# A change to a kernel

A Trainium2 kernel in Tile. Each change is traced through the code before it is run; then its result is given, and at the end why.

## The inputs

From the reference program:

~~~python
D_MODEL = 2048
BATCH = 1
SEQ = 512
DEPTH = 1
POOL_WINDOWS = (2, 4, 8, 16)
N_POOL_GROUPS = len(POOL_WINDOWS)
POOL_GROUP_WIDTH = D_MODEL // 8
POOL_WIDTH = N_POOL_GROUPS * POOL_GROUP_WIDTH
HEAD_DIM = 128
N_HEADS = D_MODEL // (2 * HEAD_DIM)
ATTN_WIDTH = N_HEADS * HEAD_DIM
Q_BLOCK = 128
N_BRANCHES = 2
BRANCH_WIDTH = POOL_WIDTH
IN_WIDTH = POOL_WIDTH + 3 * ATTN_WIDTH + N_HEADS
N_EXPERTS = 16
N_EXPERT_GROUPS = 4
EXPERTS_PER_GROUP = N_EXPERTS // N_EXPERT_GROUPS
TOP_K = 2
D_EXPERT = D_MODEL // 2
DISPATCH_BLOCK = 128
N_MOD = 6
EPS = 1e-6
kernel_name = "hybrid_pool_fox_grouped_moe_adaln"
_drawn_inputs = setup_inputs
def setup_inputs(seed: int = 0) -> dict:
    key = jax.random.key(seed)
    ks = jax.random.split(key, 20)
    nrm = jax.random.normal
    D = D_MODEL
    return {
        "x": nrm(ks[0], (BATCH, SEQ, D), jnp.float32),
        "c": nrm(ks[1], (BATCH, D), jnp.float32),
        "w_ada": nrm(ks[2], (DEPTH, D, N_MOD * D), jnp.float32) * (0.5 * D ** -0.5),
        "b_ada": 0.01 * nrm(ks[3], (DEPTH, N_MOD * D), jnp.float32),
        "norm_mix": 1.0 + 0.1 * nrm(ks[4], (DEPTH, D), jnp.float32),
        "norm_moe": 1.0 + 0.1 * nrm(ks[5], (DEPTH, D), jnp.float32),
        "w_in": nrm(ks[6], (DEPTH, D, IN_WIDTH), jnp.float32) * D ** -0.5,
        "b_forget": 3.0 + 0.5 * nrm(ks[7], (DEPTH, N_HEADS), jnp.float32),
        "w_pool": nrm(ks[8], (DEPTH, N_POOL_GROUPS, POOL_GROUP_WIDTH, POOL_GROUP_WIDTH), jnp.float32) * POOL_GROUP_WIDTH ** -0.5,
        "pool_scale": 1.0 + 0.1 * nrm(ks[9], (DEPTH, POOL_WIDTH), jnp.float32),
        "w_branch": nrm(ks[10], (DEPTH, N_BRANCHES, BRANCH_WIDTH, D), jnp.float32) * BRANCH_WIDTH ** -0.5,
        "w_gate": nrm(ks[11], (DEPTH, D, N_BRANCHES * D), jnp.float32) * D ** -0.5,
        "b_gate": 0.01 * nrm(ks[12], (DEPTH, N_BRANCHES * D), jnp.float32),
        "w_out": nrm(ks[13], (DEPTH, D, D), jnp.float32) * D ** -0.5,
        "w_router": nrm(ks[14], (D, N_EXPERTS), jnp.float32) * D ** -0.5,
        "b_router": 0.01 * nrm(ks[15], (N_EXPERTS,), jnp.float32),
        "w_exp_gate": nrm(ks[16], (DEPTH, N_EXPERTS, D, D_EXPERT), jnp.float32) * D ** -0.5,
        "w_exp_up": nrm(ks[17], (DEPTH, N_EXPERTS, D, D_EXPERT), jnp.float32) * D ** -0.5,
        "w_exp_down": nrm(ks[18], (DEPTH, N_EXPERTS, D_EXPERT, D), jnp.float32) * D_EXPERT ** -0.5,
        "norm_final": 1.0 + 0.1 * nrm(ks[19], (D,), jnp.float32),
    }
def setup_inputs(seed=0):
    import zlib
    import numpy as np
    out = dict(_drawn_inputs(seed))
    spreads = {}
    factors = {'b_ada': 2.71, 'b_gate': 46.703, 'pool_scale': 2.769}
    for name, (base, spread) in spreads.items():
        noise = np.random.default_rng([zlib.crc32(name.encode()), seed]).standard_normal(out[name].shape)
        drawn = base * np.exp(spread * noise) if base else spread * noise
        out[name] = __import__('jax').numpy.asarray(drawn.astype(out[name].dtype))
    for name, factor in factors.items():
        out[name] = (out[name] * factor).astype(out[name].dtype)
    return out
~~~

## The kernel

This version passes the check below. Parts that the changes do not touch are left out, as marked.

~~~python
import math
from contextlib import ExitStack
import concourse.bass as bass
import concourse.tile as tile
from concourse import mybir
from concourse._compat import with_exitstack
from concourse.masks import make_identity
F32 = mybir.dt.float32
F32R = mybir.dt.float32r
BF16 = mybir.dt.bfloat16
I32 = mybir.dt.int32
AF = mybir.ActivationFunctionType
ALU = mybir.AluOpType
AX = mybir.AxisListType
PSUM = bass.MemoryType.PSUM
P = 128
D = 2048
T = 512
NB = T // P
KD = D // P
H = 8
E = 16
FE = 1024
IN_W = 4104
MOD_W = 6 * D
EPS = 1e-6
BIG = 1e30
class Raw:
    def __init__(self, load, users):
        self.load, self.users, self.tile = load, users, None
# ... lines 31 to 37 stand in the diff
    def products():
        while late:
            late.pop(0)()
        it = waiting.pop(0)
        for f in it.before:
            f()
        it.mm()
# ... lines 45 to 64 stand in the diff
                products()
    while waiting:
        products()
    while late:
        late.pop(0)()
class Banks:
    def __init__(self, tiles):
        self.tiles = tiles
    def __getitem__(self, index):
        rows, cols = index
        start = cols.start or 0
        stop = 512 * len(self.tiles) if cols.stop is None else cols.stop
        n = start // 512
        assert start < stop <= 512 * (n + 1)
        return self.tiles[n][rows, start - 512 * n:stop - 512 * n]
@with_exitstack
def trunk_kernel(ctx: ExitStack, tc: tile.TileContext, x, c, w_ada, b_ada, norm_mix, norm_moe, w_in,
                 b_forget, w_pool, pool_scale, w_branch, w_gate, b_gate, w_out, w_router, b_router,
                 w_exp_gate, w_exp_up, w_exp_down, norm_final, out, dbg=None):
    nc = tc.nc
    pe, act, dve, gp, sp = nc.tensor, nc.scalar, nc.vector, nc.gpsimd, nc.sync
    ctx.enter_context(tc.manual_schedule())
    x2d = x.rearrange("b t d -> (b t) d")
    out2d = out.rearrange("b t d -> (b t) d")
    wada = w_ada.rearrange("l k m -> (l k) m")
    win = w_in.rearrange("l k m -> (l k) m")
    wgate = w_gate.rearrange("l k m -> (l k) m")
    wout = w_out.rearrange("l k m -> (l k) m")
    zrows = tc.dram_tile([T, D], F32, name="zrows")
    acc = tc.dram_tile([T, D], F32, name="acc")
    modd = tc.dram_tile([4, KD, P], F32, name="modd")
    glob = ctx.enter_context(tc.tile_pool(name="glob", bufs=1, side="left"))
# ... lines 97 to 105 left out
    cact = glob.tile([P, KD], F32, name="cact")
    aT = glob.tile([P, KD], F32, name="aT")
    aM = glob.tile([P, KD], F32, name="aM")
    rstd = glob.tile([P, NB], F32, name="rstd")
    ssq2 = glob.tile([P, NB * 8], F32, name="ssq2")
    wr = glob.tile([P, KD, E], F32, name="wr")
# ... lines 112 to 118 left out
    brow = glob.tile([P, E], F32, name="brow")
    act.dma_start(brow, bass.AP(tensor=b_router.tensor, offset=b_router.offset, ap=[[0, P], [1, E]]))
# ... lines 121 to 124 left out
    before = glob.tile([P, 16], F32, name="before")
    gp.iota(before, pattern=[[-1, 4], [1, 4]], base=0, channel_multiplier=0, allow_small_or_imprecise_dtypes=True)
    dve.tensor_scalar(before, before, 0.5, None, op0=ALU.is_gt)
# ... lines 128 to 136 left out
    cst = glob.tile([P, E], F32, name="cst")
# ... lines 138 to 142 left out
    hpool = h_stack.enter_context(tc.tile_pool(name="hpool", bufs=1, side="left"))
    hh = hpool.tile([P, KD, T], F32R, name="hh")
    hl = hpool.tile([P, KD, T], F32R, name="hl")
    ring = {}
    def open_ring(name, raws, splits):
        if ring:
            ring.pop("stack").close()
        stack = ctx.enter_context(ExitStack())
        ring["pool"] = stack.enter_context(tc.tile_pool(name=name, bufs=1, side="left", reuse_waits="tile"))
        ring.update(stack=stack, raws=raws, splits=splits)
    open_ring("ringA", 4, 3)
    ps_stack = ctx.enter_context(ExitStack())
    psB = ps_stack.enter_context(tc.tile_pool(name="psB", bufs=1, space=PSUM))
# ... lines 156 to 159 left out
    def raw_tile():
        return ring["pool"].tile([P, 2048], F32, name="raw", tag="raw", bufs=ring["raws"])
    def split_tiles(raw, n):
        hi = ring["pool"].tile([P, 1024], F32R, name="whi", tag="whi", bufs=ring["splits"])
        lo = ring["pool"].tile([P, 1024], F32R, name="wlo", tag="wlo", bufs=ring["splits"])
# ... lines 165 to 172 left out
    apool = a_stack.enter_context(tc.tile_pool(name="apool", bufs=1, side="right"))
# ... lines 174 to 187 left out
    xt = [apool.tile([P, D], F32, name=f"xt{b}") for b in range(NB)]
    xnT = apool.tile([P, KD, T], F32, name="xnT")
    sq = apool.tile([P, 1024], F32, name="sq")
    ssq = apool.tile([P, 2 * NB], F32, name="ssq")
    def newton_rstd(r, s, tmp):
        dve.tensor_scalar(s, s, 1.0 / D, EPS, op0=ALU.mult, op1=ALU.add)
# ... lines 194 to 207 left out
    for b in range(NB):
        for hf in range(2):
            xh = xt[b][:, hf * 1024:(hf + 1) * 1024]
            dve.tensor_scalar(xh, xh, rstd[:, b:b + 1], None, op0=ALU.mult)
            pt = pair((2 * b + hf) % 3)
            for k in range(8):
                pe.transpose(pt[:, k * P:(k + 1) * P], xh[:, k * P:(k + 1) * P], ident)
# ... lines 215 to 221 left out
    def ada_a_item(g, q):
        def load():
            r = raw_tile()
            rv = r.rearrange("p (k s c) -> p k s c", k=4, s=2)
            for s in range(2):
                sp.dma_start(rv[:, :, s, :],
                             wada[q * 512:(q + 1) * 512, s * D + g * GW:s * D + (g + 1) * GW].rearrange(
                                 "(k p) c -> p k c", p=P))
            return r
        raw = Raw(load, 1)
        def split():
            r = raw.tile.rearrange("p (k m) -> p k m", k=4)
            if q == 0:
                adacc[g] = apool.tile([P, 512], F32, name="adacc", tag="adacc", bufs=2)
# ... lines 236 to 249 left out
    def ada_a_fin1(g):
        def split():
# ... lines 252 to 254 left out
            a = adacc.pop(g)
            k0 = 2 * g
            for s in range(2):
                for kk in range(2):
                    i = 2 * s + kk
                    cols = slice(s * GW + kk * P, s * GW + (kk + 1) * P)
                    for k in range(KP, KD):
# ... lines 262 to 269 left out
            for k in (k0, k0 + 1):
                h32[k] = apool.tile([P, T], F32, name="h32", tag="h32", bufs=2)
# ... lines 272 to 277 left out
    def ada_a_fin2(g):
        def split():
            for k in (2 * g, 2 * g + 1):
                dve.tensor_tensor(hl[:, k, :], h32.pop(k), hh[:, k, :].bitcast(F32), ALU.subtract)
        return Item(None, split, None)
    FIRST = [(0, 0), (1, 0), (0, 1), (1, 1), (0, 2), (1, 2), (0, 3)]
    def win_a_items(g):
        def load():
            r = raw_tile()
            rows = win[g * 256:(g + 1) * 256, :].rearrange("(k p) c -> p k c", p=P)
            r2 = r.rearrange("p (k c) -> p k c", k=2)
            sp.dma_start(r2[:, :, 0:512], rows[:, :, 1024:1536])
            sp.dma_start(r2[:, :, 512:896], rows[:, :, 2048:2432])
            return r
        raw = Raw(load, 2)
        def item(kk):
# ... lines 294 to 296 left out
                cell["w"] = split_tiles(raw.tile[:, kk * 1024:(kk + 1) * 1024], 896)
            def mm():
                hi, lo = cell["w"]
                if k == 0:
                    st["accp"] = [pair(0), pair(1), pair(2)] + st["accp"]
                for i, (isk, h) in enumerate(FIRST):
                    o = st["accp"][i // 2][:, (i % 2) * 512:(i % 2) * 512 + 512]
                    w0 = isk * 512 + h * P
                    mm3(o, hi[:, w0:w0 + P], lo[:, w0:w0 + P], hh[:, k, :], hl[:, k, :], k == 0,
                        k == KD - 1)
            return [Item(raw, split), Item(None, mm)]
        return item(0) + item(1)
    wa = {g: win_a_items(g) for g in range(8)}
    a_items = []
    for g in range(7):
        a_items += [ada_a_item(g, 0)]
        if g > 1:
            a_items += [wa[g - 2][0]]
        a_items += [ada_a_item(g, 1)]
        if g > 1:
            a_items += [wa[g - 2][2]]
        if g > 0:
            a_items += [ada_a_fin1(g - 1)]
        if g > 1:
            a_items += [wa[g - 2][1], wa[g - 2][3]]
        a_items += [ada_a_item(g, 2)]
        if g > 0:
            a_items += [ada_a_fin2(g - 1)]
        a_items += [ada_a_item(g, 3)]
# ... lines 326 to 332 stand in the diff
    am_stack = ctx.enter_context(ExitStack())
    ampool = am_stack.enter_context(tc.tile_pool(name="ampool", bufs=1, side="right", reuse_waits="tile"))
    bh = ampool.tile([P, H, T], F32R, name="bh")
    bl = ampool.tile([P, H, T], F32R, name="bl")
    fpool = am_stack.enter_context(tc.tile_pool(name="fpool", bufs=1, side="right", reuse_waits="tile"))
    fa = fpool.tile([P, 8192], F32, name="fa")
    vt = fa[:, 0:4096].rearrange("p (b c) -> p b c", b=NB)
    prob = fa[:, 4096:5376]
    probT = fa[:, 5376:6656]
    lfa, lfb = fa[:, 6656:6688], fa[:, 6688:6720]
    bfrow = fa[:, 6720:6728]
    srow = fa[:, 6728:6744]
    triones = fa[:, 6784:7296]
    merged = fa.rearrange("p (n t) -> p n t", n=KD)
    UP = 16
    UW = T + UP
    fb = fpool.tile([P, 4 * 2 * UW], F32, name="fb")
    uall = fb.rearrange("p (g j t) -> p g j t", g=4, j=2)
    ft_stack = ctx.enter_context(ExitStack())
    ftpool = ft_stack.enter_context(tc.tile_pool(name="ftpool", bufs=1, side="left", reuse_waits="tile"))
    ft2 = ftpool.tile([40, T], F32R, name="ft2")
    nsel = ftpool.tile([40, H, P], F32R, name="nsel")
    cmask = ftpool.tile([P, P], BF16, name="cmask")
    identb = ftpool.tile([P, P], BF16, name="identb")
    gp.memset(triones, 1.0)
    gp.affine_select(triones[:, 0:P], triones[:, 0:P], pattern=[[1, P]], compare_op=ALU.is_ge, fill=0.0,
                     base=0, channel_multiplier=-1)
    gp.memset(cmask, 0.0)
    gp.affine_select(cmask, cmask, pattern=[[-1, P]], compare_op=ALU.is_ge, fill=-BIG, base=0,
# ... lines 362 to 399 left out
    def pair_items(w, col0, mh, ml, post, nk=KD, products=feature_major):
        items, cell = [], {}
        for q in range(nk // 8):
            def load(q=q):
                r = raw_tile()
                sp.dma_start(r.rearrange("p (k c) -> p k c", c=256),
                             w[q * 1024:(q + 1) * 1024, col0:col0 + 256].rearrange("(k p) c -> p k c", p=P))
                return r
            raw = Raw(load, 2)
            for hf in range(2):
                def split(raw=raw, hf=hf, q=q):
                    cell[q, hf] = split_tiles(raw.tile[:, hf * 1024:(hf + 1) * 1024], 1024)
                def mm(hf=hf, q=q):
                    if q == 0 and hf == 0:
                        cell["ps"] = next_pair()
                    hi, lo = cell.pop((q, hf))
                    products(cell["ps"], q * 8 + hf * 4, hi, lo, [0, 256, 512, 768], mh, ml, nk)
                items.append(Item(raw, split, mm))
        items[-1].after.append(lambda: post(cell["ps"]))
        return items
    def v_items():
        items = []
        for cg in range(3):
            cell = {}
            c0 = 3072 + 344 * cg
            for q in range(4):
                def load(q=q, c0=c0):
                    r = raw_tile()
                    sp.dma_start(r[:, 0:4 * 344].rearrange("p (k c) -> p k c", c=344),
                                 win[q * 512:(q + 1) * 512, c0:c0 + 344].rearrange("(k p) c -> p k c", p=P))
                    return r
                raw = Raw(load, 2)
                for hf in range(2):
                    def split(raw=raw, hf=hf, q=q, cell=cell):
                        cell[q, hf] = split_tiles(raw.tile[:, hf * 688:(hf + 1) * 688], 688)
                    def mm(hf=hf, q=q, cell=cell, cg=cg):
                        if q == 0 and hf == 0:
                            cell["ps"] = [next_pair(), next_pair()]
                        hi, lo = cell.pop((q, hf))
                        for b in range(NB):
                            o = cell["ps"][b // 2][:, (b % 2) * 512:(b % 2) * 512 + 344]
                            for kk in range(2):
# ... lines 442 to 446 left out
                                pe.matmul(o, lhsT=sl, rhs=hi[:, ws], start=False, stop=k == KD - 1)
                    items.append(Item(raw, split, mm))
# ... lines 449 to 455 left out
            items[-1].after.append(post)
        return items
# ... lines 458 to 472 left out
    def att_scores(h):
        p2, p3 = pair(2), pair(3)
        at = [p2[:, 896:1024], p3[:, 0:256], p2[:, 512:896], p2[:, 0:512]]
        cell = att[h] = {"p2": p2, "p3": p3}
        q, k = qk_slot(h, 0), qk_slot(h, 1)
        for i in (3, 2, 1, 0):
            n = (i + 1) * P
            pe.matmul(at[i], lhsT=q[:, i * P:(i + 1) * P], rhs=k[:, 0:n], start=True, stop=False)
            pe.matmul(at[i], lhsT=nsel[:, h, :], rhs=ft2[:, 0:n], start=False, stop=False)
            pe.matmul(at[i][:, i * P:n], lhsT=identb, rhs=cmask, start=False, stop=True)
        for i in (3, 2, 1, 0):
# ... lines 484 to 486 left out
            dve.tensor_reduce(nm, at[i], axis=AX.X, op=ALU.max, negate=True)
            act.activation(pr, at[i], AF.Exp, bias=nm, accum_out=sm)
# ... lines 489 to 504 left out
    def att_values(h):
        o = att.pop(h)["p3"][:, 512:1024]
# ... lines 507 to 511 left out
    def put_first(pairs):
        for i, (isk, h) in enumerate(FIRST):
            if i // 2 in pairs:
                put_qk(h, isk, st["accp"][i // 2][:, (i % 2) * 512:(i % 2) * 512 + 512])
    items = v_items()
    items[0].before.append(lambda: put_first((0, 1)))
    items[1].before.append(lambda: put_first((2, 3)))
    items[3].after.append(mixer_consts)
    items[-1].after.append(forget)
    items[-1].after.append(lambda: rot.update(ids=[0, 1], i=0))
    def k3_items():
        out_, cell = [], {}
        def load():
            r = raw_tile()
            sp.dma_start(r.rearrange("p (k c) -> p k c", c=P),
                         win[:, 2048 + 384:2048 + 512].rearrange("(k p) c -> p k c", p=P))
            return r
        raw = Raw(load, 2)
        for hf in range(2):
            def split(hf=hf):
                cell[hf] = split_tiles(raw.tile[:, hf * 1024:(hf + 1) * 1024], 1024)
            def mm(hf=hf):
# ... lines 534 to 536 left out
                for kk in range(8):
                    k = hf * 8 + kk
                    ws = slice(kk * P, (kk + 1) * P)
                    mm3(cell["ps"][:, 0:T], hi[:, ws], lo[:, ws], hh[:, k, :], hl[:, k, :], k == 0, k == KD - 1)
# ... lines 541 to 583 left out
    def pool_items():
        def load():
            r = raw_tile()
            sp.dma_start(r.rearrange("p (q c) -> p q c", c=256),
                         w_pool.rearrange("l g (k p) c -> p (l g k) c", p=P))
            return r
        raw = Raw(load, 4)
# ... lines 591 to 607 left out
    def open_g():
        ft_stack.close()
        gp_["pool"] = g_stack.enter_context(tc.tile_pool(name="gpool", bufs=1, side="left", reuse_waits="tile"))
    def ada_b_items(vi, hf):
        cell, out_ = {}, []
        c0 = vi * D + hf * 1024
        for q in range(8):
            def load(q=q):
                r = raw_tile()
                sp.dma_start(r.rearrange("p (k c) -> p k c", k=2),
                             wada[q * 256:(q + 1) * 256, c0:c0 + 1024].rearrange("(k p) c -> p k c", p=P))
                return r
            raw = Raw(load, 1)
            def split(q=q, raw=raw):
                if q == 0:
                    cell["a"] = gp_["pool"].tile([P, 1024], F32, name="acc", tag="acc", bufs=2)
# ... lines 624 to 642 left out
    def mod_rows():
        ps = bank(6)
        rows = gp_["pool"].tile([P, 1024], F32, name="acc", tag="acc", bufs=2)[0:KD, 0:512]
        for i, v in enumerate((shiftM, gateM, gateA, aM)):
            pe.transpose(ps[0:KD, i * P:(i + 1) * P], v, ident)
        dve.tensor_copy(rows, ps[0:KD, :])
        sp.dma_start(modd.rearrange("s k p -> k s p"), rows.rearrange("k (s p) -> k s p", p=P))
    def branch_items(br, p):
        cell = {}
        def gate_post(ps):
            cell["g"] = g = gp_["pool"].tile([P, 2 * T], F32, name="gS", tag="gS", bufs=2)
            for j in range(2):
                n = br * KD + 2 * p + j
# ... lines 656 to 664 left out
        return (pair_items(wgate, br * D + p * 256, hh, hl, gate_post),
# ... lines 666 to 670 left out
    for br in (1, 0):
        for p in range(8):
            gi, yi = branch_items(br, p)
            if br == 1 and p < 4:
                for it, f in zip(gi + yi, pool_windows(p)):
                    it.after.append(f)
# ... lines 677 to 679 left out
            if br == 0 and p == 7:
                for n in range(KD):
                    it = gi[-1] if n < 5 else yi[0] if n < 10 else yi[1]
                    it.after.append(lambda n=n: split_merged(n))
# ... lines 684 to 690 left out
    items += main
    pool_steps = range(pool_at, pool_at + 7)
    ns = slot = 0
    for i, it in enumerate(gates):
        items.append(it)
        if i in pool_steps:
            continue
        while ns < len(side) and (ns < slot * len(side) / (len(gates) - 15)
                                  or i + 1 in pool_steps and side[ns - 1] is None):
            if side[ns] is not None:
                items.append(side[ns])
# ... lines 702 to 705 left out
    b3, c_ = {}, {}
    lg_pair = {}
    def open_b3():
        am_stack.close()
        g_stack.close()
        b3["pool"] = b3_stack.enter_context(tc.tile_pool(name="b3pool", bufs=1, side="left", reuse_waits="tile"))
        rot.update(ids=[0, 1], i=0)
        lg_pair["t"] = pair(3)
        c_["pool"] = c_stack.enter_context(tc.tile_pool(name="cpool", bufs=1, side="right", reuse_waits="tile"))
        c_["sh"] = c_["pool"].tile([P, D], F32, name="shrow")
        c_["gm"] = c_["pool"].tile([P, D], F32, name="gmrow")
        for i, n in enumerate(("sh", "gm")):
            m = modd[i:i + 1].rearrange("s k p -> s (k p)")
            sp.dma_start(c_[n], m.to_broadcast([P, D]))
    def shift_logits():
        w3 = b3["pool"].tile([P, KD, E], F32, name="wshift")
        dve.tensor_tensor(w3, wr, shiftM[:, :, None].to_broadcast([P, KD, E]), ALU.mult)
        wsum = b3["pool"].tile([P, E], F32, name="wsum")
        dve.tensor_reduce(wsum, w3.rearrange("p k e -> p e k"), axis=AX.X, op=ALU.add)
        b3["wsum"] = wsum
    def shift_sum():
        pe.matmul(lg_pair["t"][:, 0:E], lhsT=ones, rhs=b3["wsum"], start=True, stop=True)
        dve.tensor_copy(cst, lg_pair["t"][:, 0:E])
    def b3_tile(name, n=1024):
        return b3["pool"].tile([P, n], F32, name=name, tag=name, bufs=1)
    def out_items(p):
# ... lines 732 to 757 left out
                for b in range(NB):
                    pe.transpose(ps[:, j * T + b * P:j * T + (b + 1) * P],
                                 cell["z"][:, b * 256 + j * P:b * 256 + (j + 1) * P], ident)
                act.activation(zT[:, j * T:(j + 1) * T], ps.tiles[j], AF.Copy)
            cell["zT"] = zT
        def logits():
            lg = lg_pair["t"][:, 512:512 + NB * E]
            for j in range(2):
                k = 2 * p + j
                for b in range(NB):
                    pe.matmul(lg[:, b * E:(b + 1) * E], lhsT=cell["zT"][:, j * T + b * P:j * T + (b + 1) * P],
                              rhs=wr[:, k, :], start=k == 0 and b == 0, stop=k == KD - 1,
                              skip_group_check=True)
        it = pair_items(wout, p * 256, hh, hl, post, products=token_major)
        return it, x_load, z_turn, logits
    outs = [out_items(p) for p in range(8)]
    b3_items = []
    for p in range(8):
        it = outs[p][0]
        if p == 0:
            gates[-1].after += [open_b3, outs[0][1]]
        else:
            it[1].after.append(outs[p - 1][2])
            it[2].after.append(outs[p - 1][3])
            it[1].after.append(outs[p][1])
        b3_items += it
    b3_items[0].after.append(shift_logits)
    b3_items[2].after.append(shift_sum)
    NCR, LSC, LEAD = 8, 2, 4
# ... lines 787 to 794 stand in the diff
        return [c_tile(f"{n}{e % 2}", [P, KD, P], F32R) for n in ("xh", "xl")]
    def x_rows(n, i):
        return c_tile(f"{n}{i}", [P, KD, P], F32R).rearrange("p k s -> p (k s)").bitcast(F32)
    def g_rows():
        t = c_tile("glr", [P, 2 * FE])
        return t[:, 0:FE], t[:, FE:]
    def g_parts():
        t = c_tile("glp", [P, 2, 8, P], F32R)
        return t[:, 0], t[:, 1]
    def w_parts(i):
        return [c_tile(f"{n}{i}", [P, 2048], F32R) for n in ("chi", "clo")]
    c_["splits"] = 0
    def csplit(raw, pieces=1, eng=dve):
        hi, lo = w_parts(c_["splits"] % (LSC + 1))
        c_["splits"] += 1
        n = 2048 // pieces
        for o in range(0, 2048, n):
            act.activation(hi[:, o:o + n], raw[:, o:o + n], AF.Copy)
            eng.tensor_tensor(lo[:, o:o + n], raw[:, o:o + n], hi[:, o:o + n].bitcast(F32), ALU.subtract)
        return hi, lo
    xs, gs, sets = {}, {}, {}
    def cset(e):
        return Banks([bank(4 * (e % 2) + n) for n in range(4)])
    def rows3(ps, sh, sl, hi, lo, first, last, order=(0, 1, 2, 3)):
        parts = [(sh, hi), (sh, lo), (sl, hi)]
        steps = [(n, i) for n in order for i in range(3)] if last else [(n, i) for i in range(3) for n in order]
        for n, i in steps:
            rows, w = parts[i]
            pe.matmul(ps.tiles[n], lhsT=rows, rhs=w[:, n * 512:(n + 1) * 512], start=first and i == 0,
# ... lines 824 to 831 stand in the diff
        raw = Raw(load, 1)
        def split():
            cell["w"] = csplit(raw.tile, eng=gp if e == 0 and k == 0 else dve)
        def mm():
            if k == 0:
                sets[e] = cset(e)
            xh, xl = xs[e]
            rows3(sets[e], xh[:, k, :], xl[:, k, :], *cell.pop("w"), k == 0, k == KD - 1, (0, 2, 1, 3))
# ... lines 840 to 847 stand in the diff
        def split():
            cell["w"] = csplit(raw.tile, 2 if e == E - 1 and k > 5 else 1)
        def mm():
            if k == 0:
                sets[e] = cset(e)
            gh, gl = gs[e]
            rows3(sets[e], gh[:, k, :], gl[:, k, :], *cell.pop("w"), k == 0, k == 7)
        return Item(raw, split, mm)
    def slot_rows(tensor, e, to):
        gp.indirect_dma_start(out=to, out_offset=None, in_=tensor[:],
                              in_offset=bass.IndirectOffsetOnAxis(ap=r_["dest"][:, e:e + 1], axis=0),
                              bounds_check=T - 1, oob_is_err=False)
    def gather(e):
        g = xs[e] = c_tile("G", [P, D]) if e else xs[0]
        slot_rows(zrows, e, g)
    def prep_rows(e, g, q):
        qs = slice(q * 512, (q + 1) * 512)
        dve.scalar_tensor_tensor(g[:, qs], g[:, qs], r_["tab"][:, e, 0:1], c_["sh"][:, qs], op0=ALU.mult, op1=ALU.add)
    turns = {}
    def prep_turn(e, q):
        if q == 0:
            xh, xl = x_parts(e)
            turns[e] = xs[e], cset(max(e, 1))
            xs[e] = (xh, xl)
        (g, ps), (xh, xl) = turns[e], xs[e]
        qs = slice(q * 512, (q + 1) * 512)
        fh, fl = (t.rearrange("p k s -> p (k s)")[:, qs] for t in (xh, xl))
        for k in range(4 * q, 4 * q + 4):
# ... lines 876 to 878 left out
    def glu(e):
        s1, s2 = g_rows()
# ... lines 881 to 896 left out
    def weigh(e):
        y = c_tile("y", [P, D])
        for q in range(4):
            qs = slice(q * 512, (q + 1) * 512)
            dve.scalar_tensor_tensor(y[:, qs], sets[e].tiles[q], r_["tab"][:, e, 1:2], c_["gm"][:, qs], op0=ALU.mult,
# ... lines 902 to 908 left out
    def norm_load(b):
        fin[b] = t = c_tile("y", [P, D]) if b == 2 else x_rows(*{0: ("xh", 0), 1: ("xl", 0), 3: ("xl", 1)}[b])
        sp.dma_start(t, acc[b * P:(b + 1) * P, :])
    def norm_square(b):
        if b == 0:
            fin["ssq"] = c_tile("ns", [P, 2 * NB])
        for q in range(2):
            act.activation(g_rows()[0], fin[b][:, q * FE:(q + 1) * FE], AF.Square,
                           accum_out=fin["ssq"][:, 2 * b + q:2 * b + q + 1])
        gp.tensor_mul(fin[b], fin[b], c_["nf"])
    def norm_rstd(b0, b1):
        s1, r, t1 = (c_tile(n, [P, b1 - b0], F32, 2) for n in ("n1", "nr", "nt"))
# ... lines 921 to 931 left out
    def gather_last():
        xs["last"] = c_tile("G", [P, D])
        slot_rows(acc, E - 1, xs["last"])
    def finish():
        e, g = E - 1, xs["last"]
        y = x_rows("xh", 1)
        ssq, s1, r1, t1 = (c_tile(n, [P, w]) for n, w in (("es", 4), ("e1", 1), ("er", 1), ("et", 1)))
        for q in range(4):
            qs = slice(q * 512, (q + 1) * 512)
            dve.scalar_tensor_tensor(y[:, qs], sets[e].tiles[q], r_["tab"][:, e, 1:2], c_["gm"][:, qs], op0=ALU.mult,
# ... lines 942 to 944 left out
            if q == 0:
                norm_store(3)
            if q < 2:
                gp.tensor_mul(y[:, qs], y[:, qs], c_["nf"][:, qs])
        dve.tensor_reduce(s1, ssq, axis=AX.X, op=ALU.add)
        newton_rstd(r1, s1, t1)
        act.activation(y[:, 0:FE], y[:, 0:FE], AF.Copy, scale=r1)
        dve.scalar_tensor_tensor(y[:, FE:], y[:, FE:], r1, c_["nf"][:, FE:], op0=ALU.mult, op1=ALU.mult)
        gp.indirect_dma_start(out=out2d, out_offset=bass.IndirectOffsetOnAxis(ap=r_["dest"][:, e:e + 1], axis=0),
                              in_=y, in_offset=None, bounds_check=T - 1, oob_is_err=False)
    r_ = {}
    gu = {e: [gu_item(e, k) for k in range(KD)] for e in range(E)}
    dn = {e: [d_item(e, k) for k in range(8)] for e in range(E)}
    c_items = gu[0][:]
    for e in range(E):
        nxt = gu.get(e + 1, [])
        c_items += nxt[:LEAD] + dn[e] + nxt[LEAD:]
        if nxt:
            gu[e][15].after.append(lambda e=e: glu(e))
            nxt[LEAD - 3].after.append(lambda e=e: glu_turn(e))
        else:
            gu[e][15].now += [lambda e=e: glu(e), lambda e=e: glu_turn(e)]
        if e + 1 < E:
            dn[e][7].after.append(lambda e=e: put_out(e))
    dn[14][7].after.append(gather_last)
    gu[15][9].after += [lambda b=b: norm_load(b) for b in range(3)]
    gu[15][15].after.append(lambda: norm_load(3))
    gu[15][15].after += [lambda: norm_square(0), lambda: norm_square(1), lambda: norm_rstd(0, 2)]
# ... lines 973 to 986 stand in the diff
        return
    b3_stack.close()
    ring.pop("stack").close()
    h_stack.close()
    kept = ctx.enter_context(tc.tile_pool(name="kept", bufs=1, side="left", reuse_waits="tile"))
    c_["left"] = ctx.enter_context(tc.tile_pool(name="cleft", bufs=1, side="left", reuse_waits="tile"))
    rt_stack = ctx.enter_context(ExitStack())
    rt = rt_stack.enter_context(tc.tile_pool(name="rt", bufs=1, side="left", reuse_waits="tile"))
    NBE = NB * E
    def rtile(name, n=NBE, dt=F32, bufs=1):
        return rt.tile([P, n], dt, name=name, tag=name, bufs=bufs)
    def b_e(t):
        return t.rearrange("p (b e) -> p b e", e=E)
    def over(t, n):
        return t[:, :, None].to_broadcast([P, t.shape[1], n])
    v4 = kept.tile([P, NBE * 4], F32, name="v4")
# ... lines 1003 to 1008 stand in the diff
    eid, thr, mb3 = rtile("eid", P), rtile("thr", P), rtile("mb3", NB * NR, BF16)
    gp.memset(mb3, 0.0)
    for j in range(3):
        js = slice(32 * j, 32 * j + 32)
        gp.memset(thr[js], 128.0 * (j + 1))
        gp.iota(eid[js], pattern=[[0, P]], base=0, channel_multiplier=1, allow_small_or_imprecise_dtypes=True)
    s4, rs2, t4 = (glob.tile([P, NB], F32, name=n) for n in ("s4", "rs2", "t4"))
    dve.tensor_reduce(s4, ssq2.rearrange("p (b k) -> p b k", k=8), axis=AX.X, op=ALU.add)
    newton_rstd(rs2, s4, t4)
    lg = rtile("lg")
    dve.tensor_tensor(b_e(lg), b_e(lg_pair["t"][:, 512:512 + NBE]), over(rs2, E), ALU.mult)
    dve.tensor_tensor(b_e(lg), b_e(lg), cst[:, None, :].to_broadcast([P, NB, E]), ALU.add)
    m4 = rtile("m4", NB)
    dve.tensor_reduce(m4, b_e(lg), axis=AX.X, op=ALU.max)
    dve.tensor_tensor(b_e(lg), b_e(lg), over(m4, E), ALU.subtract)
    pr = rtile("pr")
    act.activation(pr, lg, AF.Exp)
    c_items[0].split()
    c_items[0].split = None
    dve.tensor_reduce(t4, b_e(pr), axis=AX.X, op=ALU.add)
    dve.reciprocal(t4, t4)
    dve.tensor_tensor(b_e(pr), b_e(pr), over(t4, E), ALU.mult)
    sel = rtile("sel")
    dve.tensor_tensor(b_e(sel), b_e(pr), brow[:, None, :].to_broadcast([P, NB, E]), ALU.add)
    sg = sel.rearrange("p (g i) -> p g i", i=4)
    ge = rtile("ge", 4 * NBE)
    ge4 = ge.rearrange("p (g j i) -> p g j i", j=4, i=4)
    dve.tensor_tensor(ge4, sg[:, :, :, None].to_broadcast([P, NBE // 4, 4, 4]),
# ... lines 1037 to 1039 left out
    n1, n2, top = rtile("n1"), rtile("n2"), rtile("top")
    dve.tensor_reduce(n1.rearrange("p (g i) -> p g i", i=4), ge4.rearrange("p g j i -> p g i j"), axis=AX.X, op=ALU.add)
    dve.tensor_reduce(n2.rearrange("p (g i) -> p g i", i=4), ge4, axis=AX.X, op=ALU.add)
    dve.tensor_tensor(n1, n1, n2, ALU.subtract)
    tg = top.rearrange("p (g i) -> p g i", i=4)
    dve.tensor_tensor(tg, n1.rearrange("p (g i) -> p g i", i=4), prev[:, None, :].to_broadcast([P, NBE // 4, 4]),
                      ALU.is_lt)
    dve.tensor_mul(sel, sel, top)
    g1, g2 = rtile("g1", 16), rtile("g2", 16)
    dve.tensor_reduce(g1, sg, axis=AX.X, op=ALU.add)
    v3, o3 = (t.rearrange("p (b n) -> p b n", n=4) for t in (g1, g2))
    dve.tensor_reduce(m4, v3, axis=AX.X, op=ALU.max)
    dve.tensor_tensor(o3, v3, over(m4, 4), ALU.is_equal)
    dve.tensor_tensor(o3, o3, prio[:, None, :].to_broadcast([P, NB, 4]), ALU.mult)
    dve.tensor_reduce(m4, o3, axis=AX.X, op=ALU.max)
    dve.tensor_tensor(o3, o3, over(m4, 4), ALU.is_equal)
    mb = kept.tile([P, NBE], BF16, name="mb")
    dve.tensor_tensor(mb.rearrange("p (g i) -> p g i", i=4), tg, over(g2, 4), ALU.mult)
    pp = bank(0)
    pe.matmul(pp[:, 0:NBE], lhsT=striu, rhs=mb, start=True, stop=False, skip_group_check=True)
    for b in range(1, NB):
        pe.matmul(pp[:, b * E:NBE], lhsT=onesb, rhs=mb[:, 0:NBE - b * E], start=False, stop=b == NB - 1,
                  skip_group_check=True)
    dve.tensor_mul(pr, pr, mb)
    dve.tensor_reduce(t4, b_e(pr), axis=AX.X, op=ALU.add)
    dve.reciprocal(t4, t4)
    dve.tensor_tensor(vv[:, :, :, 2], b_e(pr), over(t4, E), ALU.mult)
    dve.tensor_copy(vv[:, :, :, 1], over(rs2, E))
    posm = kept.tile([P, NBE], F32, name="posm")
    dve.scalar_tensor_tensor(posm, pp[:, 0:NBE], 1.0, mb, op0=ALU.add, op1=ALU.mult)
    r_["tab"] = tab = glob.tile([P, E, 2], F32, name="tab")
# ... lines 1071 to 1077 stand in the diff
    def table(e):
        ps, oh = bank(4 * (e % 2) + 1), ohs.pop(e)
        for b in range(NB):
            pe.matmul(ps[:, 0:4], lhsT=oh[:, b, :], rhs=vv[:, b, e, :], start=b == 0, stop=b == NB - 1)
        dve.tensor_scalar(dest[:, e:e + 1], ps[:, 0:1], float(T), None, op0=ALU.add)
        dve.tensor_copy(tab[:, e, :], ps[:, 1:3])
    more, morei = kept.tile([P, 17], F32, name="more"), kept.tile([1, 17], I32, name="morei")
    def overflow_list():
        full, fullb = rtile("full", 1), rtile("fullb", 1, BF16)
        place, oh8 = rtile("place", 1), rtile("oh8", 8)
        dve.tensor_copy(mb3.rearrange("p (b j e) -> p b j e", b=NB, j=3)[:, :, :, 0:E],
                        b_e(mb)[:, :, None, :].to_broadcast([P, NB, 3, E]))
        def filled():
            po = bank(5)
            for b in range(NB):
                pe.matmul(po[0:NR, 0:1], lhsT=mb3[:, b * NR:(b + 1) * NR], rhs=onesb[:, 0:1], start=b == 0,
                          stop=b == NB - 1)
            dve.tensor_tensor(fullb[0:NR], po[0:NR, 0:1], thr[0:NR, 0:1], ALU.is_gt)
            dve.tensor_copy(full[0:NR], fullb[0:NR])
        def placed():
            pq = bank(6)
            pe.matmul(pq[0:NR, 0:1], lhsT=striu[0:NR, 0:NR], rhs=fullb[0:NR], start=True, stop=True)
            dve.scalar_tensor_tensor(place[0:NR], pq[0:NR, 0:1], 1.0, full[0:NR], op0=ALU.add, op1=ALU.mult)
            dve.tensor_scalar(oh8[0:NR], slot1[0:NR, 0:8], place[0:NR], None, op0=ALU.is_equal)
        def listed():
            pl = bank(7)
            pe.matmul(pl[:, 0:8], lhsT=eid[0:NR], rhs=oh8[0:NR], start=True, stop=True)
            pe.matmul(pl[:, 8:16], lhsT=thr[0:NR], rhs=oh8[0:NR], start=True, stop=True)
            pe.matmul(pl[:, 16:17], lhsT=ones[0:NR], rhs=full[0:NR], start=True, stop=True)
# ... lines 1107 to 1109 left out
    def close_routing():
        rt_stack.close()
        last = ctx.enter_context(tc.tile_pool(name="last", bufs=1, side="left", reuse_waits="tile"))
        c_["nf"] = last.tile([P, D], F32, name="nf")
        act.dma_start(c_["nf"], bass.AP(tensor=norm_final.tensor, offset=norm_final.offset, ap=[[0, P], [1, D]]))
    def blocks_past_first():
        n_more = nc.values_load(morei[0:1, 16:17], min_val=0, max_val=7)
        with tc.For_i(0, n_more, 1) as i:
            e = nc.values_load(morei[0:1, bass.ds(i, 1)], min_val=0, max_val=E - 1)
            first = c_tile("first", [P, 1])
            dve.tensor_copy(first, more[:, bass.ds(i + 8, 1)])
            place4, val4 = c_tile("place4", [P, NB]), c_tile("val4", [P, NB, 4])
# ... lines 1122 to 1125 left out
            oh = w_parts(1)[0].bitcast(F32)
            for b in range(NB):
                dve.tensor_scalar(oh[:, b * P:(b + 1) * P], slot1, place4[:, b:b + 1], None, op0=ALU.is_equal)
                pe.matmul(ps[:, 0:4], lhsT=oh[:, b * P:(b + 1) * P], rhs=val4[:, b, :], start=b == 0,
                          stop=b == NB - 1)
            tb, di = c_tile("tb", [P, 4]), c_tile("di", [P, 1], I32)
# ... lines 1132 to 1138 left out
            dve.scalar_tensor_tensor(row, row, tb[:, 1:2], c_["sh"], op0=ALU.mult, op1=ALU.add)
# ... lines 1140 to 1156 left out
            turned(row, D, his, los)
            ps = cset(0)
            for k in range(KD):
                rows, ks = slice(k % 8 * P, k % 8 * P + P), slice(k * P, (k + 1) * P)
                rows3(ps, his[k // 8][:, rows], los[k // 8][:, rows],
                      *weights([(0, wg3[bass.ds(e, 1), ks, :]), (FE, wu3[bass.ds(e, 1), ks, :])]),
                      k == 0, k == KD - 1)
            glr = row[:, 0:FE]
            for q in range(2):
                qs = slice(q * 512, (q + 1) * 512)
                act.activation(glr[:, qs], ps.tiles[q], AF.Silu)
                dve.tensor_mul(glr[:, qs], ps.tiles[2 + q], glr[:, qs])
            turned(glr, FE, his, los)
            ps = cset(0)
            for k in range(8):
                ks = slice(k * P, (k + 1) * P)
                rows3(ps, his[0][:, ks], los[0][:, ks], *weights([(0, wd3[bass.ds(e, 1), ks, :])]), k == 0, k == 7)
            for q in range(4):
                qs = slice(q * 512, (q + 1) * 512)
                dve.scalar_tensor_tensor(row[:, qs], ps.tiles[q], tb[:, 2:3], c_["gm"][:, qs], op0=ALU.mult,
                                         op1=ALU.mult)
            gp.indirect_dma_start(out=acc[:], out_offset=idx, in_=row, in_offset=None, bounds_check=T - 1,
                                  oob_is_err=False, compute_op=ALU.add)
    slot_hits(0)
    table(0)
    gather(0)
    def prep_first():
        for q in range(4):
            prep_rows(0, xs[0], q)
        prep_turn(0, 0)
    for q in range(1, 4):
        gu[0][q].before.append(lambda q=q: prep_turn(0, q))
    c_items.insert(1, Item(None, prep_first))
    for e in range(E - 1):
        (dn[e - 1][4] if e else gu[0][2]).after.append(lambda e=e: slot_hits(e + 1))
        gu[e][LEAD + 1].after.append(lambda e=e: table(e + 1))
        gu[e][LEAD + 1].after.append(lambda e=e: gather(e + 1))
        for q in range(4):
            gu[e][11 + q // 2].after.append(lambda e=e, q=q: prep_rows(e + 1, xs[e + 1], q))
            gu[e][13 + q // 2].after.append(lambda e=e, q=q: prep_turn(e + 1, q))
    gu[0][6].after.append(close_routing)
# ... lines 1198 to 1204 stand in the diff
_OUTS = [((1, T, D), "float32")]
def kernel(**inputs):
    import numpy as _np
    import concourse.bacc as _bacc
    from concourse.bass_utils import run_bass_kernel_spmd as _run
    nc = _bacc.Bacc("TRN2", target_bir_lowering=False, num_devices=1)
    arrays, args = {}, []
    for name in _INS:
        a = _np.ascontiguousarray(inputs[name])
        arrays[f"in_{name}_dram"] = a
        args.append(nc.dram_tensor(f"in_{name}_dram", a.shape, mybir.dt.from_np(a.dtype),
                                   kind="ExternalInput").ap())
    for i, (shape, dtype) in enumerate(_OUTS):
        dt = mybir.dt.from_np(_np.dtype(dtype))
        args.append(nc.dram_tensor(f"out_{i}_dram", shape, dt, kind="ExternalOutput").ap())
    with tile.TileContext(nc) as tc:
        trunk_kernel(tc, *args)
    r = _run(nc, [arrays], core_ids=[0])
    return r.results[0]["out_0_dram"]
~~~

## The check

Each version is built for the chip and then run in the instruction-level simulator with its race detector on. The run must end, and the outputs must be finite and agree with the reference within bounds. A version can fail by a data race, a semaphore race, a deadlock, NaN or inf, wrong values, a read of memory that it has not written, or a refusal by the build. The simulator fills memory that was never written with NaN and refuses most reads of bytes that still belong to an earlier tile. Tile gives a tile its slot at its first write; tiles of one tag take their slots in the order in which the code first writes them, while other ready work may be reordered; a deadlock over slots is found when the kernel is built. The race detector takes semaphore waits and drains, with what follows from them, as order. Queue order serves between TensorE's matmuls and transposes, except in the row-tile case below; on another engine it does not order a compute instruction's write after an earlier compute instruction's read, whatever the distance. It also counts as data races, when nothing orders them, two engines on one PSUM bank and 32-partition quadrant, reads included; two matmuls from different row tiles of one tiling mode into one bank and quadrant; and two Pool instructions in which different Q7 cores both read or both write the same 16 partitions, the cores being counted from each operand's start partition. A wait on an engine's compute instruction covers its earlier compute instructions. Most reads of SBUF or PSUM bytes last written under another tensor's name are refused, padding included.

## Change 1, to the kernel above

~~~diff
--- before.py
+++ after.py
@@ -31,7 +31,32 @@
 class Item:
     def __init__(self, raw=None, split=None, mm=None):
         self.raw, self.split, self.mm, self.before, self.now, self.after = raw, split, mm, [], [], []
-def run_items(items, bufs, split_ahead, held=0):
+class Ring:
+    def __init__(self, size, held=0):
+        self.size, self.held = size, held
+    def take(self, now, n):
+        if self.held >= self.size:
+            return None
+        self.held += 1
+        return True
+    def give(self, tile):
+        self.held -= 1
+class Slots:
+    def __init__(self, lent):
+        self.free, self.lent, self.used = [], lent, {}
+    def take(self, now, n):
+        for i, (make, spans) in enumerate(self.lent):
+            if i not in self.used and any(a <= now and n <= b for a, b in spans):
+                self.used[i] = make()
+                return self.used[i]
+        return self.free.pop(0) if self.free else None
+    def give(self, tile):
+        for i, t in self.used.items():
+            if t is tile:
+                del self.used[i]
+                return
+        self.free.append(tile)
+def run_items(items, ring, split_ahead):
     n = len(items)
     nl = 0
     waiting, late = [], []
@@ -45,20 +70,21 @@
         for f in it.now:
             f()
         late.extend(it.after)
-    for it in items:
+    for i, it in enumerate(items):
         while nl < n:
             r = items[nl].raw
             if r is not None and r.tile is None:
-                if held >= bufs:
+                tile = ring.take(i, nl)
+                if tile is None:
                     break
-                r.tile = r.load()
-                held += 1
+                r.tile = r.load() if tile is True else r.load(tile)
             nl += 1
         if it.split:
             it.split()
         if it.raw is not None:
             it.raw.users -= 1
-            held -= it.raw.users == 0
+            if it.raw.users == 0:
+                ring.give(it.raw.tile)
         if it.mm:
             waiting.append(it)
             if len(waiting) > split_ahead:
@@ -326,7 +352,7 @@
     a_items += [wa[5][0], ada_a_item(7, 0), ada_a_fin1(6), wa[5][2], wa[5][1], wa[5][3], ada_a_item(7, 1),
                 ada_a_fin2(6), wa[6][0], wa[6][2], wa[6][1], wa[6][3], ada_a_item(7, 2), wa[7][0], wa[7][2],
                 ada_a_item(7, 3), ada_a_fin1(7), ada_a_fin2(7), wa[7][1], wa[7][3]]
-    run_items(a_items, ring["raws"], ring["splits"] - 1)
+    run_items(a_items, Ring(ring["raws"]), ring["splits"] - 1)
     a_stack.close()
     open_ring("ringB", 3, 2)
     RB, LSB = 3, 1
@@ -787,8 +813,8 @@
     wg3 = w_exp_gate.rearrange("l e k f -> (l e) k f")
     wu3 = w_exp_up.rearrange("l e k f -> (l e) k f")
     wd3 = w_exp_down.rearrange("l e f d -> (l e) f d")
-    def craw_tile():
-        return c_["pool"].tile([P, 2048], F32, name="craw", tag="craw", bufs=NCR)
+    def craw_tile(i):
+        return c_["pool"].tile([P, 2048], F32, name=f"craw{i}")
     def c_tile(name, shape, dt=F32, bufs=1):
         return c_["left"].tile(shape, dt, name=name, tag=name, bufs=bufs)
     def x_parts(e):
@@ -824,8 +850,7 @@
                       stop=last and i == 2)
     def gu_item(e, k):
         cell = {}
-        def load():
-            r = craw_tile()
+        def load(r):
             sp.dma_start(r[:, 0:FE], wg3[e, k * P:(k + 1) * P, :])
             sp.dma_start(r[:, FE:], wu3[e, k * P:(k + 1) * P, :])
             return r
@@ -840,8 +865,7 @@
         return Item(raw, split, mm)
     def d_item(e, k):
         cell = {}
-        def load():
-            r = craw_tile()
+        def load(r):
             sp.dma_start(r, wd3[e, k * P:(k + 1) * P, :])
             return r
         raw = Raw(load, 1)
@@ -973,14 +997,16 @@
     dn[15][1].after += [lambda: norm_square(2), lambda: norm_store(0)]
     dn[15][6].after += [lambda: norm_store(1), lambda: norm_square(3), lambda: norm_rstd(2, 4), lambda: norm_store(2)]
     dn[15][7].after.append(finish)
+    craws = []
     def prefetch(it):
-        it.raw.tile = it.raw.load()
+        craws.append(craw_tile(len(craws)))
+        it.raw.tile = it.raw.load(craws[-1])
     for i in range(NCR):
         b3_items[3 + 3 * i].after.append(lambda i=i: prefetch(c_items[i]))
     sqrt_set = glob.tile([P, 1], F32, name="sqrtset")
     b3_items[-1].before.append(lambda: act.activation(sqrt_set, epst, AF.Sqrt))
     items += b3_items
-    run_items(items, RB, LSB)
+    run_items(items, Ring(RB), LSB)
     outs[7][2]()
     outs[7][3]()
     if dbg == "B3":
@@ -1003,6 +1029,24 @@
     vv = v4.rearrange("p (b e c) -> p b e c", e=E, c=4)
     gp.tensor_copy(vv[:, :, :, 0], over(tokid, E))
     gp.memset(vv[:, :, :, 3], 0.0)
+    at = {id(it): n + (n > 0) for n, it in enumerate(c_items)}
+    def step(e, k):
+        return at[id((gu[e] + dn[e])[k])] if 0 <= e < E else -9 if e < 0 else len(at)
+    GU15, D7 = KD - 1, KD + 7
+    lent = [(lambda n=n, i=i: x_rows(n, i), [(step(e, GU15) + 4, step(e + 1, 13)) for e in range(i - 2, E - 1, 2)])
+            for i in (1, 0) for n in ("xh", "xl")]
+    lent.append((lambda: c_tile("y", [P, D]), [(step(e, D7) + 5, step(e + 1, D7)) for e in range(-1, E - 1)]))
+    lent.append((lambda: c_tile("glr", [P, 2 * FE]), [(step(e + 1, 1) + 4, step(e + 1, GU15)) for e in range(-1, E - 1)]))
+    lent[-1][1][0] = (0, step(0, GU15))
+    lent.append((lambda: c_tile("glp", [P, 2, 8, P], F32R).rearrange("p o k s -> p (o k s)").bitcast(F32),
+                 [(step(e, D7) + 4, step(e + 2, 1)) for e in range(-1, E - 2)]))
+    slots = Slots(lent)
+    for n, it in enumerate(c_items):
+        if it.raw.tile is None:
+            t = slots.take(0, n + 1)
+            if t is None:
+                break
+            it.raw.tile = it.raw.load(t)
     xs[0] = c_tile("G", [P, D])
     gp.memset(xs[0], 0.0)
     NR = 96
@@ -1071,7 +1115,7 @@
     r_["dest"] = dest = glob.tile([P, E], I32, name="dest")
     ohs = {}
     def slot_hits(e):
-        oh = rtile("oh", NB * P) if e < 2 else g_rows()[0][:, 0:NB * P]
+        oh = rtile("oh", NB * P) if e < 2 else c_tile("G", [P, D])[:, 0:NB * P]
         ohs[e] = oh = oh.rearrange("p (b s) -> p b s", b=NB)
         dve.tensor_tensor(oh, slot1[:, None, :].to_broadcast([P, NB, P]),
                           b_e(posm)[:, :, e:e + 1].to_broadcast([P, NB, P]), ALU.is_equal)
@@ -1198,7 +1242,7 @@
     for f in overflow_list():
         f()
     blocks_past_first()
-    run_items(c_items, NCR, LSC, NCR)
+    run_items(c_items, slots, LSC)
 _INS = ["x", "c", "w_ada", "b_ada", "norm_mix", "norm_moe", "w_in", "b_forget", "w_pool", "pool_scale",
         "w_branch", "w_gate", "b_gate", "w_out", "w_router", "b_router", "w_exp_gate", "w_exp_up",
         "w_exp_down", "norm_final"]
~~~

### Trace

1. The hunks, in order.
- `Ring` and `Slots` replace the counter in `run_items`, and `load` may now receive a tile.
- ringA uses `Ring(4)` and ringB uses `Ring(3)`.
- The shared `craw` tag with eight buffers becomes `craw0..7`, each a persistent [128,2048] F32 tile.
- `gu_item` and `d_item` loads write the given tile.
- `prefetch` makes the eight craws.
- A table of lent tags (xh1, xl1, xh0, xl0, y, glr, glp) gets windows, and early loads go into them.
- `slot_hits` for e>=2 moves from `glr` to `G`.
- The main run uses `slots`.

2. `Ring`. The old code tested `held >= bufs`, loaded, and subtracted one when `users == 0`. `take` and `give` do exactly that. `r.load()` runs when `tile is True`. The first two phases are unchanged.

3. Index map. `at` adds one for n>0 because `c_items.insert(1, ...)` comes later. So gu[0][k>=1] is k+1. For e>=1, gu[e][k<4] is 24e-7+k and gu[e][k>=4] is 24e+1+k, while dn[e][j] is 24e+21+j for e<15. For expert 15, gu[15][15] is 376 and dn[15] is 377..384. The early loop passes n+1, which agrees with this map.

4. Delay. With `split_ahead` 2, the mm of item s is issued at trip s+2. Its `after` runs at trip s+3, after the split of that trip. The loads of a trip come before its split.

5. Start. Craws hold items 0..7 of the original list. The early loop asks for index 9: xh1 has (-5,14) and is taken. Index 10 gets xl1, and xh0 and xl0 have (-5,-9), which is never open. Index 11 gets y (-4,28), 12 gets glr (0,16) and 13 gets glp (-5,18). Index 14 finds `free` empty, so the loop breaks. In the run, trip 0 gives craw0 back and loads resume. Item 0 was split early, and its raw is still given back once.

6. Window closings for x. `prep_turn(e+1, 0)` sits in gu[e][13].after. For e=0 that is index 14, run at trip 17, while the last xh1 loan is split by trip 14. In a middle expert, x_parts(e) is last read by the mm of 24e+16, issued at 24e+18. The loan opens at 24e+20 and ends at 24e+38. The next x_parts of that parity comes at 24e+41. These bounds close it.

7. Window closings for glr and glp. `glu_turn(e)` is in gu[e+1][1].after, index 24e+18, run at 24e+21. The glr loan opens at 24e+22 and ends at 24e+40, and the next `glu` is at 24e+43. glp is read by dn[e][7], whose mm is issued at 24e+30. Its loan spans 24e+32 to 24e+42, and the next `glu_turn` comes at 24e+45. Both fit.

8. Window closing for y, middle expert. `put_out(e)` runs at 24e+31. The loan spans 24e+33 to 24e+52, and the next `put_out` is at 24e+55. The slot wait covers the DMA that reads y.

9. The end is different: does `norm_load` meet a loan? It is in gu[15][9].after, index 370, run at trip 373. Around there the open windows are xh0/xl0 (356,374), glr (358,376) and y (369,384). Running the loads from trip 332 with eight craws full: xh1=340, xl1=341, glr=343, then glr=352, glp=353, y=354, y=363, xh0=364, xl0=365, glr=368. At trip 366 the next load is 375, past the x windows. Craws take 375 and 376. At trip 369 the freed glr is refused for 377, and y is lent to item 377. Craws then take 378..384, the last at trip 376.

10. So at trip 373 `norm_load(0)` and `norm_load(1)` find xh0 and xl0 already read, at trips 364 and 365. `norm_load(2)` makes a new `y` while the lent y still has its reads ahead, in the split of trip 377. Is this a slot cycle? A tile is released after all its accessors, so the SP DMA into the new y must wait for the ScalarE copies and VectorE subtracts of item 377. Those need raw 377 (loaded at trip 369, earlier on SP) and chi/clo freed by the mm of item 374. Raws 374..376 and their x parts are also already requested. Loads behind `norm_load(2)` on SP are 383 and 384, needed only at trips 383 and 384. `norm_square(0)` first appears at trip 379. No instruction before split 377 needs `fin[2]`, so the wait has no cycle on these lines. It costs an SP stall.

11. Could y be lent again over `fin[2]`? A take needs nl<385. Every load is placed by trip 376, and the lent y returns only at trip 377. No second loan arises.

12. Persistent craws. A DMA writes craw again after ScalarE and VectorE (or GpSimd for item 0) have read it. Python order puts `give` after `split`, and Tile tracks the write after those reads. Eight tiles of 8 KiB equal the former eight buffers.

13. `slot_hits` in `G`. `slot_hits(e+1)` runs at 24e+4, and the previous G was last read by `prep_turn(e, 3)`, queued on gu[e-1][14], run at 24e-6. `table(e+1)` precedes `gather(e+1)` in the same `after`, at 24e+9. The gather makes a new G and leaves out-of-range rows unwritten. Where `slot_hits` used `G`, columns 0..511 there hold finite one-hot values. `memset(xs[0], 0.0)` gave the first G its full contents. Those rows get weight zero and an out-of-range scatter index, so they do not reach the result.

14. Lent views. xh/xl are F32R tiles bitcast to F32, as `x_rows` already does, and glp flattens to 2048 columns. SP DMA fills all 2048 columns, as both loaders show. Later users write fresh tiles of the same tag.

15. `blocks_past_first` runs after the five early loans and before their reads. A tag among xh1, xl1, y, glr and glp taken inside it would wait for reads behind the loop, a deadlock. The lines that name `row`, `his`, `los` and the raw buffer are left out. The printed ones take `w_parts(1)` and small tiles. G, xh0, xl0 and w_parts(0) are not lent at that point either. Nothing visible closes the cycle.

16. Weighing. The riskiest new access is y lent to item 377 across `norm_load(2)`. It rests on raw 377 having been requested at trip 369 and on nothing before its split using `fin[2]`. The second risk is the unseen overflow body. Both would show as a deadlock. The printed lines give no failure, so the forecast is a pass with moderate confidence.

Verdict before the run: it passes the check (chance of passing: 62 in 100).

### Result

The version passed the check.

## Why change 1 passed

A near version deadlocked:

~~~text
DeadlockException: Deadlock detected!
Tile xh1_9741 (needed by I-9751, InstActivation from kernel.py::900) is waiting for a slot of tag 'xh1' (without tag= or offset=, a tile's tag is its name) of pool 'cleft' (bufs=1); all of that tag's slots are held by xh1_8789.
If the tiles on a line above must be live at the same time, raise bufs= for their tag or give some of them another tag.
  line 1263, in kernel: with tile.TileContext(nc) as tc:
~~~

From that version to this one:

~~~diff
--- before.py
+++ after.py
@@ -43,17 +43,18 @@
         self.held -= 1
 class Slots:
-    def __init__(self, own, lent):
-        self.free, self.lent, self.used = list(own), lent, []
+    def __init__(self, lent):
+        self.free, self.lent, self.used = [], lent, {}
     def take(self, now, n):
-        for tile, spans in self.lent:
-            if not any(u is tile for u in self.used) and any(a <= now and n <= b for a, b in spans):
-                self.used.append(tile)
-                return tile
+        for i, (make, spans) in enumerate(self.lent):
+            if i not in self.used and any(a <= now and n <= b for a, b in spans):
+                self.used[i] = make()
+                return self.used[i]
         return self.free.pop(0) if self.free else None
     def give(self, tile):
-        left = [u for u in self.used if u is not tile]
-        if len(left) == len(self.used):
-            self.free.append(tile)
-        self.used = left
+        for i, t in self.used.items():
+            if t is tile:
+                del self.used[i]
+                return
+        self.free.append(tile)
 def run_items(items, ring, split_ahead):
     n = len(items)
@@ -1033,12 +1034,12 @@
         return at[id((gu[e] + dn[e])[k])] if 0 <= e < E else -9 if e < 0 else len(at)
     GU15, D7 = KD - 1, KD + 7
-    lent = [(x_rows(n, i), [(step(e, GU15) + 4, step(e + 1, 13)) for e in range(i - 2, E - 1, 2)])
+    lent = [(lambda n=n, i=i: x_rows(n, i), [(step(e, GU15) + 4, step(e + 1, 13)) for e in range(i - 2, E - 1, 2)])
             for i in (1, 0) for n in ("xh", "xl")]
-    lent.append((c_tile("y", [P, D]), [(step(e, D7) + 5, step(e + 1, D7)) for e in range(-1, E - 1)]))
-    lent.append((c_tile("glr", [P, 2 * FE]), [(step(e + 1, 1) + 4, step(e + 1, GU15)) for e in range(-1, E - 1)]))
+    lent.append((lambda: c_tile("y", [P, D]), [(step(e, D7) + 5, step(e + 1, D7)) for e in range(-1, E - 1)]))
+    lent.append((lambda: c_tile("glr", [P, 2 * FE]), [(step(e + 1, 1) + 4, step(e + 1, GU15)) for e in range(-1, E - 1)]))
     lent[-1][1][0] = (0, step(0, GU15))
-    lent.append((c_tile("glp", [P, 2, 8, P], F32R).rearrange("p o k s -> p (o k s)").bitcast(F32),
+    lent.append((lambda: c_tile("glp", [P, 2, 8, P], F32R).rearrange("p o k s -> p (o k s)").bitcast(F32),
                  [(step(e, D7) + 4, step(e + 2, 1)) for e in range(-1, E - 2)]))
-    slots = Slots([], lent)
+    slots = Slots(lent)
     for n, it in enumerate(c_items):
         if it.raw.tile is None:
~~~

It holds because each loan gets its own tile. `take` calls `self.used[i] = make()`, and the table stores lambdas such as `lambda n=n, i=i: x_rows(n, i)`. A loan of `xh1` is therefore one tile, read for the last time in its item's split. The next `x_parts` of that parity then takes the slot from a tile with no accesses left.

The near version built `x_rows(n, i)` once, in the table, and lent that same tile in every window. For `xh1` the windows are (-5, 14), then (44, 62). Between them, at trip 17, `prep_turn(1, 0)` calls `x_parts(1)`, which makes a new `xh1` tile. With `bufs=1`, the old tile would have to give up its slot there, yet its next loan still writes it later.

The message says exactly this: `xh1_9741`, needed by activation I-9751 (likely the copy in `prep_turn`), waits while `xh1_8789` holds the only slot. The rule is Tile's, from the message: all slots of the tag were held. That a tile keeps its slot until all its accessors are done is stated of Tile's releases.

The loans, recounted, fall between the tag's regular uses, except the last `y` loan. The last `xh0` and `xl0` window, (356, 374), itself reaches past `norm_load(0)` at trip 373, but the loans made in it are items 364 and 365, split before that. That one goes to item 377 and is still unread when `norm_load(2)` is traced at trip 373. Nothing before its split needs `fin[2]`.

On a chip. No chip run of this version is shown, and a pass in the simulator leaves that open.

The trace in hindsight. Steps 6 to 8 and 10 decided it: the windows, and the `y` overlap. They assume a fresh tile per loan. Step 14 says only "Later users write fresh tiles of the same tag" and does not test the lender's side, where the near version broke.

Step 10 is false in "Loads behind `norm_load(2)` on SP are 383 and 384": trip 373 loads 381, so 382, 383 and 384 follow it, 382 being needed at trip 382. The conclusion stands. Step 4's "issued at trip s+2" fails for item 0, since item 1 has no mm and item 0 is issued at trip 3, and for items 383 and 384, which are issued after the last trip. Step 9 is false in "with eight craws full" and in three of its loans. Counted from trip 0, `y` is lent to item 339 and a craw is free at trip 332, so `glr` goes to 344 and not 343, `glp` goes to 352 and not 353, and `glr` is not lent to 352. From `y=354` on its list is right.

Step 15 rested on left-out lines; the pass settles its doubt for the build. Step 13's zero weight also rests partly on left-out lines.

To carry over. When idle single-buffer tiles are lent out between their regular uses under `tc.manual_schedule()`, check that every loan makes a fresh tile, since one tile object lent again after a newer tile of its tag cannot release its slot when the engine that first writes the newer tile comes to its use of the old one only later in the written order. Then check each window against the trips where the tag's regular users come.
